# A change to a kernel

A Trainium2 kernel in raw Bass for eight cores. Each change is traced through the code before it is run; then its result is given, and at the end why.

## The inputs

From the reference program:

~~~python
D_MODEL = 4096
BATCH = 4
SEQ = 2048
DEPTH = 1
SGU_WIDTH = D_MODEL
SGU_GROUPS = 16
SGU_GROUP_DIM = SGU_WIDTH // SGU_GROUPS
CHUNK = 128
DIFF_HEADS = 16
DIFF_HEAD_DIM = D_MODEL // (2 * DIFF_HEADS)
DIFF_V_DIM = 2 * DIFF_HEAD_DIM
DIFF_QK_WIDTH = DIFF_HEADS * 2 * DIFF_HEAD_DIM
DIFF_WIDTH = DIFF_HEADS * DIFF_V_DIM
Q_BLOCK = 128
D_FF = 11008
CONV_WIDTH = 3
EPS = 1e-6
NEG_INF = -1e30
IN_SPLITS = (SGU_WIDTH, SGU_WIDTH, DIFF_QK_WIDTH, DIFF_QK_WIDTH, DIFF_WIDTH, SGU_WIDTH, DIFF_WIDTH)
IN_WIDTH = sum(IN_SPLITS)
kernel_name = "hybrid_sgu_diffattn_convffn_adaln"
def setup_inputs(seed: int = 0) -> dict:
    key = jax.random.key(seed)
    ks = jax.random.split(key, 24)
    L, D, F = DEPTH, D_MODEL, D_FF
    nrm = lambda k, shape, s: jax.random.normal(k, shape, jnp.float32) * s
    return {
        "x": nrm(ks[0], (BATCH, SEQ, D), 1.0),
        "c": nrm(ks[1], (BATCH, D), 1.0),
        "w_ada": nrm(ks[2], (L, D, 6 * D), 0.5 * D ** -0.5),
        "b_ada": nrm(ks[3], (L, 6 * D), 0.02),
        "norm1_g": 1.0 + nrm(ks[4], (L, D), 0.02),
        "norm2_g": 1.0 + nrm(ks[5], (L, D), 0.02),
        "w_in": nrm(ks[6], (L, D, IN_WIDTH), D ** -0.5),
        "sgu_norm_g": 1.0 + nrm(ks[7], (L, SGU_WIDTH), 0.02),
        "w_spatial": nrm(ks[8], (L, SGU_GROUPS, CHUNK, CHUNK), CHUNK ** -0.5),
        "b_spatial": 1.0 + nrm(ks[9], (L, SGU_GROUPS, CHUNK), 0.02),
        "q_norm_g": 1.0 + nrm(ks[10], (L, DIFF_HEAD_DIM), 0.02),
        "k_norm_g": 1.0 + nrm(ks[11], (L, DIFF_HEAD_DIM), 0.02),
        "lambda_q1": nrm(ks[12], (L, DIFF_HEAD_DIM), 0.1),
        "lambda_k1": nrm(ks[13], (L, DIFF_HEAD_DIM), 0.1),
        "lambda_q2": nrm(ks[14], (L, DIFF_HEAD_DIM), 0.1),
        "lambda_k2": nrm(ks[15], (L, DIFF_HEAD_DIM), 0.1),
        "subln_g": 1.0 + nrm(ks[16], (L, DIFF_V_DIM), 0.02),
        "w_out": nrm(ks[17], (L, D, D), D ** -0.5),
        "w_ff_up": nrm(ks[18], (L, D, 2 * F), D ** -0.5),
        "conv_w": nrm(ks[19], (L, CONV_WIDTH, 2 * F), CONV_WIDTH ** -0.5),
        "conv_b": nrm(ks[20], (L, 2 * F), 0.02),
        "w_ff_down": nrm(ks[21], (L, F, D), F ** -0.5),
    }
~~~

## The kernel

This version passes the check below. Parts that the changes do not touch are left out, as marked.

~~~python
import math
from contextlib import ExitStack
import numpy as np
import concourse.bass as bass
import concourse.mybir as mybir
from concourse.bass_utils import run_bass_kernel_spmd
F32 = mybir.dt.float32
BF16 = mybir.dt.bfloat16
I32 = mybir.dt.int32
AF = mybir.ActivationFunctionType
ALU = mybir.AluOpType
AX = mybir.AxisListType
# ... lines 13 to 16 left out
def tiles_of(n, tw):
    return [(t0, min(tw, n - t0)) for t0 in range(0, n, tw)]
def even_tiles(n, mx):
    k = -(-n // mx)
    out, t = [], 0
    for i in range(k):
        w = n // k + (1 if i < n % k else 0)
        out.append((t, w))
# ... lines 25 to 35 stand in the diff
        self.NALI = max([256] + [r.nali for r in self.roles])
        o, n = {}, 0
        for name, w in [("ali", self.NALI), ("subg", 256), ("cT", self.FC), ("bada", 6 * self.FC), ("n1g", self.FC), ("n2g", self.FC),
                        ("sgug", self.FC), ("qg", 1), ("kg", 1), ("lam", 4), ("eps", 1),
                        ("convw", 3 * 2 * self.FFC), ("convb", 2 * self.FFC)]:
            o[name] = (n, w)
            n += w
        self.coff, self.NCST = o, n
class Role:
    def __init__(self, c, half):
        self.half = half
        if half == 0:
            self.ctx, self.base, self.lt, self.qo, self.nq, self.no, self.halo = 0, 0, c.CUT, 0, c.CUT, c.CUT, 0
        else:
            self.ctx, self.base, self.lt = c.BASE, c.BASE, c.S - c.BASE
            self.halo = 2
            self.qo = c.CUT - 2 - c.BASE
            self.nq, self.no = c.S - c.CUT + 2, c.S - c.CUT
        self.lk = self.base + self.lt
        self.nkb = -(-self.lk // 128)
        self.lb0 = self.base // 128
        self.nlb = self.nkb - self.lb0
        self.qblocks = []
        for b in range(self.nlb):
            s, e = max(b * 128, self.qo), min(b * 128 + 128, self.lt)
            self.qblocks.append((self.lb0 + b, s - b * 128, e - s, s - self.qo))
        self.nali = c.H * self.nkb
        self.ltiles = even_tiles(self.lt, 512)
        self.qtiles = even_tiles(self.nq, 512)
        self.otiles = even_tiles(self.no, 512)
    def rows(self, kb):
        return min(128, self.lk - kb * 128)
class Sem:
    def __init__(self, h, name):
        self.h, self.name, self.count = h, name, 0
class SemPool:
    def __init__(self, nc, stack):
        self.nc, self.stack, self.h = nc, stack, []
# ... lines 74 to 77 left out
class Buf:
    __slots__ = ("name", "last_w", "readers", "over")
    def __init__(self, name, over=()):
        self.name, self.last_w, self.readers, self.over = name, None, {}, list(over)
class Op:
    __slots__ = ("eng", "fns", "deps", "sem", "val", "needs_sig", "is_dma", "idx")
class Prog:
    ENG = ("pe", "act", "dve", "pool", "sp")
    def __init__(self, pool):
        self.pool, self.nsem = pool, 0
        self.q = {e: [] for e in self.ENG}
        self.nops = 0
# ... lines 90 to 93 left out
    dsem = sem
    def op(self, eng, fns, reads=(), writes=(), dsem=None, deps=(), acc=False):
        if callable(fns):
            fns = [fns]
        o = Op()
        o.eng, o.fns, o.is_dma = eng, fns, dsem is not None
        o.sem = o.val = None
        o.needs_sig = False
        o.idx = self.nops
        self.nops += 1
        dd = {id(d): d for d in deps if d is not None}
        for b in reads:
            if b.last_w is not None:
                dd[id(b.last_w)] = b.last_w
        for b in writes:
            for ob in b.over:
                if ob.last_w is not None:
                    dd[id(ob.last_w)] = ob.last_w
                for r in ob.readers.values():
                    dd[id(r)] = r
            b.over = []
            if b.last_w is not None and not (acc and b.last_w.eng == eng and not b.last_w.is_dma):
                dd[id(b.last_w)] = b.last_w
            for r in b.readers.values():
                dd[id(r)] = r
        o.deps = list(dd.values())
        for d in o.deps:
            d.needs_sig = True
        key = ("dma", o.idx) if o.is_dma else eng
        for b in reads:
            b.readers[key] = o
        for b in writes:
            b.last_w = o
            b.readers = {}
        if o.is_dma:
            o.sem = dsem
            dsem.count += 16 * len(fns)
            o.val = dsem.count
            o.needs_sig = True
        self.q[eng].append(o)
        return o
# ... lines 135 to 169 left out
class Arena:
    def __init__(self, ap, lo, hi):
        self.ap, self.top, self.hi = ap, lo, hi
    def alloc(self, shape, dt):
        n = 1
        for s in shape[1:]:
            n *= s
        words = n if dt != BF16 else (n + 1) // 2
        off = self.top
        self.top += words
        assert self.top <= self.hi, f"arena overflow {self.top} > {self.hi}"
        v = self.ap[:, off:off + words]
        if dt != F32:
            v = v.bitcast(dt)[:, 0:n]
        if len(shape) == 3:
            v = v.rearrange("p (a b) -> p a b", a=shape[1])
        elif len(shape) == 4:
            v = v.rearrange("p (a b c) -> p a b c", a=shape[1], b=shape[2])
        return v
class Ring:
    def __init__(self, P, A, name, n, shape, dt, dma=False, over=(), views=None):
        self.v = views or [A.alloc(shape, dt) for _ in range(n)]
        self.b = [Buf(f"{name}{i}", over) for i in range(n)]
        self.s = [P.dsem(f"{name}{i}") for i in range(n)] if dma else None
        self.n, self.i = n, 0
    def next(self):
        k = self.i % self.n
        self.i += 1
        return k
class Front:
    def __init__(self, X, dst, Bd, src, tiles, A, nx):
        c, P = X.c, X.P
        self.X, self.dst, self.Bd, self.src, self.tiles, self.FC = X, dst, Bd, src, tiles, c.FC
        tw = max(w for _, w in tiles)
        n = sum(w for _, w in tiles)
        self.xin = Ring(P, A, "fx", nx, [128, tw], F32, dma=True)
        self.sq = Ring(P, A, "fsq", 2, [128, tw], F32)
        self.acc = A.alloc([128, n], F32)
        self.rsb = A.alloc([128, n], F32)
        self.rsT = A.alloc([128, -(-n // 128)], F32)
        nt = len(tiles)
        self.Bacc, self.Brsb, self.BrsT = ([Buf(f"f{k}{i}") for i in range(nt)] for k in "abt")
        self.bufs = self.xin.b + self.sq.b + self.Bacc + self.Brsb + self.BrsT
        self.todo = [(ti, fc) for ti in range(nt) for fc in range(c.FC)]
        self.got = []
# ... lines 215 to 218 left out
    def load(self, fc, a, w):
        k = self.xin.next()
        xv = self.xin.v[k][:, 0:w]
        self.X.P.op("sp", lambda e: e.dma_start(out=xv, in_=self.src[fc * 128:(fc + 1) * 128, a:a + w]), writes=[self.xin.b[k]], dsem=self.xin.s[k])
        return xv, self.xin.b[k]
    def raw(self, ti, fc):
        X, P = self.X, self.X.P
# ... lines 226 to 240 left out
    def roots(self, ti):
        X, P = self.X, self.X.P
        assert X.cur == LNEXP
        a, w = self.tiles[ti]
        D = X.c.D
# ... lines 246 to 258 left out
    def token_sum(self, ti, b, m, o, bk):
        X = self.X
        X.P.op("pe", lambda e: e.matmul(o, lhsT=self.acc[:, b:b + m], rhs=X.ones_f[:, 0:2], start=True, stop=True), reads=[self.Bacc[ti], X.Bones], writes=[X.Bps[bk]], acc=True)
    def invert(self, src, dst, m, bk, B):
        X, P = self.X, self.X.P
# ... lines 264 to 269 left out
    def final(self, ti, fc):
        X, P = self.X, self.X.P
# ... lines 272 to 279 left out
    def gen(self, fn, ti):
        for fc in range(self.FC):
            fn(ti, fc)
            yield
class Ctx:
    def __init__(self, c, r, P, T, arena, AW, ps):
        self.c, self.r, self.P, self.T, self.arena, self.AW, self.ps = c, r, P, T, arena, AW, ps
        self.Bps = [Buf(f"ps{i}") for i in range(8)]
        self.clk = 0.0
        self.delayed = []
        self.pend = set()
        self.bg = None
        self.bg_every = 1e9
        self.bg_last = 0.0
# ... lines 294 to 300 stand in the diff
            due = [d for d in self.delayed if d[0] <= self.clk]
            if not due:
                break
            d = min(due, key=lambda x: (x[0], x[1]))
# ... lines 305 to 309 left out
    def bg_step(self):
        try:
            next(self.bg)
# ... lines 313 to 339 left out
    def force(self, key):
        while key in self.pend:
            d = min(self.delayed, key=lambda x: (x[0], x[1]))
            self.delayed.remove(d)
            self.done(d)
# ... lines 345 to 363 left out
    def mm(self, bk, out, pairs, reads, ncols, sub=4):
        n = len(pairs)
        self.busy.add(bk)
        for s in range(0, n, sub):
            fns = [(lambda e, l=l, rr=rr, i=i: e.matmul(out, lhsT=l, rhs=rr, start=(i == 0), stop=(i == n - 1)))
# ... lines 369 to 373 left out
    def cc(self, name, i=0, w=1):
        o, _ = self.c.coff[name]
        return self.cst[:, o + i:o + i + w]
    def setup(self):
        c, r, P, T = self.c, self.r, self.P, self.T
        FC = c.FC
        AW = self.AW
# ... lines 381 to 402 left out
        P.op("sp", lambda e: e.dma_start(out=self.cst, in_=T["cst"]), writes=[self.Bcst], dsem=P.dsem("cst"))
        idt = P.dsem("id")
        P.op("sp", [lambda e: e.dma_start(out=self.ident, in_=T["msk"][:, 0, :]),
                    lambda e: e.dma_start(out=self.tri, in_=T["msk"][:, 1, :])], writes=[self.Bid], dsem=idt)
# ... lines 407 to 434 left out
    def w_issue(self, now):
        P = self.P
        while self.issued < len(self.stream):
# ... lines 438 to 442 left out
            P.op("pool", lambda e, dst=dst, src=src: e.dma_start(out=dst.rearrange("p a b -> p (a b)"), in_=src),
                 writes=[self.wr.b[k]], dsem=self.wr.s[k])
# ... lines 445 to 447 left out
        self.slot_of, self.before = [], []
# ... lines 449 to 469 left out
        c, P = self.c, self.P
# ... lines 471 to 487 left out
    def fill(self, dst, Bd, src, t0, tiles, A, over, AX1, over1, AX2, over2):
        c, P = self.c, self.P
        FC, D = c.FC, c.D
# ... lines 491 to 494 left out
        acc = A.alloc([128, tw_max], F32); Bacc = Buf("acc", over)
        rs = [A.alloc([128, w], F32) for _, w in tiles]
        Brs = [Buf(f"rs{i}", over) for i in range(len(tiles))]
        def load(xin, ti, fc):
# ... lines 499 to 501 left out
            P.op("sp", lambda e: e.dma_start(out=xv, in_=src[fc * 128:(fc + 1) * 128, t0 + a:t0 + a + w]), writes=[xin.b[k]], dsem=xin.s[k])
# ... lines 503 to 524 left out
        def steps(fn, xin):
# ... lines 526 to 538 left out
    def norm_epi(self, bk, o, w, gname, dst, Bdst, after=None, key=None):
        P = self.P
        sqb = self.sqb
# ... lines 542 to 566 left out
    def gemm_t(self, wv, wb, hb, Bh, htiles, lt, epi, span=None):
        lo, hi = span or (0, lt)
# ... lines 569 to 575 left out
    def mixer(self):
        c, r, P, T = self.c, self.r, self.P, self.T
        D, H, FC = c.D, c.H, c.FC
        W = lambda kind, h: T["w_in"][kind * (D // 256) + h]
        OU, OVA, OQ, OK, OVB, OGA, OGB = range(7)
        LT, NQ = r.lt, r.nq
        hloc = Arena(self.arena, self.R2, self.R1).alloc([128, FC, LT], BF16)
        A1 = Arena(self.arena, self.R1, self.WR0)
        ada_late = [self.ada_unit(part, p) for part in (2, 3, 4, 5) for p in range(D // 256)]
        hold = min(6, len(ada_late))
        ada_hold = ada_late[len(ada_late) - hold:]
        ada_late = ada_late[:len(ada_late) - hold]
# ... lines 588 to 594 stand in the diff
        else:
            n0, src = r.ctx, T["x_ctx"]
            hx = A1.alloc([128, FC, n0], BF16)
            AF1 = Arena(self.arena, self.R2, self.R1)
        tiles0 = tiles_of(n0, 384)
        NT = len(tiles0)
        B0 = [Buf(f"h{i}") for i in range(NT)]
        fr = Front(self, hx, B0, src, tiles0, AF1, 12)
        st = Ring(P, A1, "st", 4 if r.half else 12, [128, 512 if r.half else 256], BF16, dma=True)
        for k in range(3, 5):
            self.wr.v.append(AF1.alloc([128, FC, 256], BF16))
            self.wr.b.append(Buf(f"w{k}"))
            self.wr.s.append(P.dsem(f"w{k}"))
        over1 = fr.bufs + st.b + self.wr.b[3:]
# ... lines 609 to 615 left out
        units = [scale_unit(p, u) for p, u in enumerate(scale)]
        def v_raw(h, wv, wb, span):
            def epi(b, m, bk, o):
                ti = b * 128 // 384
                self.force(("rs", ti))
# ... lines 621 to 627 stand in the diff
                self.bg_drain()
                if ti + 1 < NT:
                    self.bg_set(fr.gen(fr.raw, ti + 1), 0.85 * ng * -(-w // 128) * blk)
                for h, (wv, wb) in enumerate(held):
                    v_raw(h, wv, wb, (a, a + w))
        def v_last(held):
            P.op("dve", lambda e: e.tensor_copy(out=self.shb, in_=self.modT[:, 0:FC]), reads=[self.Bmod[0]], writes=[self.Bshb])
            fr.again()
            for ti, (a, w) in enumerate(tiles0):
                for i, (wv, wb) in enumerate(held):
                    v_raw(H - ng + i, wv, wb, (a, a + w))
# ... lines 639 to 653 left out
        else:
# ... lines 655 to 657 left out
            Bh = [Buf(f"h{i}", gone) for i in range(len(ftiles))]
            self.sqb = Ring(P, A1, "sqb", 2, [128, 512], BF16)
            self.rq = Ring(P, A1, "rq", 1, [128, 512], F32)
            q1, q2 = self.fill(hloc, Bh, T["x_loc"], 0, ftiles, A1, [], Arena(self.arena, self.R2, self.R1), gone,
                               Arena(self.arena, self.WR0 + 2 * self.SW, self.MID), [self.wr.b[2]])
            for b in Bh:
# ... lines 664 to 670 stand in the diff
                    x()
                    yield
            def k_ctx(h, wv, wb, tiles):
                def epi(l, t0, w, bk, o):
# ... lines 675 to 681 stand in the diff
                for ti, t in enumerate(tiles0):
                    if ti == NT - 1:
                        self.bg_drain()
                    for h, (wv, wb) in enumerate(held):
                        k_ctx(h, wv, wb, [t])
                if H > nk:
                    span = (H - nk) * 2 * FC * sum(w / 2.4 + 2.5 for _, w in ctt)
                    self.bg_set(fill_gen(), span * 0.9 / len(fills))
            nk = min(2, ng)
            units += self.together([(W(OK, h), None, 2, None, 2) for h in range(nk)], k_first)
            for h in range(nk, H):
                units.append((W(OK, h), lambda wv, wb, h=h: k_ctx(h, wv, wb, ctt), 2, None, 2))
# ... lines 694 to 707 stand in the diff
                dv = self.vst.v[k][0:m, :]
# ... lines 709 to 715 stand in the diff
                if ti == len(ftiles) - 1:
                    self.bg_drain()
                if ti == 0:
                    va_bufs()
                for h, (wv, wb) in enumerate(held):
                    va(h, wv, wb, (a, a + w))
# ... lines 722 to 725 left out
        for h in range(h0, H):
            def cva(wv, wb, h=h):
# ... lines 728 to 732 left out
                if h == H - 1:
                    self.tab(LNEXP)
                    P.op("dve", lambda e: e.tensor_reduce(out=self.sst, in_=self.ssq, axis=AX.X, op=ALU.add), reads=[self.Bssq], writes=[self.Brv])
                    P.op("act", lambda e: e.activation(out=self.sst, in_=self.sst, func=AF.Ln, bias=self.cc("eps"), scale=1.0 / D),
                         reads=[self.Bcst], writes=[self.Brv])
                    P.op("act", lambda e: e.activation(out=self.rvA, in_=self.sst, func=AF.Exp, scale=-0.5), writes=[self.Brv])
            if r.half == 1 and h < 2:
                units.append((W(OVA, h), cva, 2 if h == 0 else (2,), None, 0 if h else 2))
            else:
                seq.append((W(OVA, h), cva, True))
        hd = {}
# ... lines 744 to 779 stand in the diff
            k = h % 2
            KT, V = hd["KT"], hd["V"]
# ... lines 782 to 795 stand in the diff
            for l in range(2):
                self.mm(bk, o[:, l:l + 1], [(wv[:, kc, l * 128:(l + 1) * 128], self.shb[:, kc:kc + 1]) for kc in range(FC)], [wb, self.Bshb], 1, sub=FC)
            bv, dg = self.bv.v[0], self.dg.v[0]
            P.op("dve", lambda e: e.tensor_copy(out=bv, in_=o), reads=[self.Bps[bk]], writes=[self.bv.b[0]])
            for l in range(2):
                P.op("dve", lambda e, l=l: e.tensor_scalar_mul(out=dg[:, l, :], in0=self.ident, scalar1=bv[:, l:l + 1]), reads=[self.bv.b[0], self.Bid], writes=[self.dg.b[0]], acc=True)
            def spread():
                b2 = self.bank()
                o2 = self.ps[:, b2 * 512:b2 * 512 + 256]
                P.op("pe", lambda e: e.matmul(o2, lhsT=self.ones_f, rhs=dg.rearrange("p a b -> p (a b)"), start=True, stop=True), reads=[self.dg.b[0], self.Bones], writes=[self.Bps[b2]])
                P.op("dve", lambda e: e.tensor_scalar_mul(out=self.bl.v[h % 2], in0=o2, scalar1=self.omlam), reads=[self.Bps[b2], self.Blam], writes=[self.bl.b[h % 2]])
                if r.half == 1:
                    P.op("dve", lambda e: e.tensor_copy(out=self.vb.v[0], in_=o2), reads=[self.Bps[b2]], writes=[self.vb.b[0]])
            self.later(2000, spread, ["bias"])
        def load_sgu(h):
            m = r.rows(r.nkb - 1)
            full = r.nlb if m == 128 else r.nlb - 1
# ... lines 813 to 819 stand in the diff
        for j, (g, o, w, q0) in enumerate(r.qblocks):
            if w == 128 and groups and len(groups[-1]) < 4 and r.qblocks[groups[-1][0]][2] == 128:
                groups[-1].append(j)
            else:
                groups.append([j])
        def sgu_items(h):
            wsT = self.wsT
            P.op("dve", lambda e: e.tensor_tensor(out=wsT.v[0], in0=wsT.v[0], in1=self.tri, op=ALU.mult), reads=[self.Bid], writes=[wsT.b[0]])
            for j in range(r.nlb):
                m = r.rows(r.lb0 + j)
                P.op("dve", lambda e, j=j, m=m: e.tensor_scalar_mul(out=self.wsj.v[j][0:m, :], in0=wsT.v[0][0:m, :], scalar1=self.rvA[0:m, j:j + 1]),
# ... lines 831 to 836 left out
        def sgu_group(h, js, e2):
            nb = len(js)
            g, o, w, q0 = r.qblocks[js[0]]
            bk = self.bank()
            pv = self.ps[:, bk * 512:bk * 512 + nb * w]
            fns = []
            for i, j in enumerate(js):
                m = r.rows(r.lb0 + j)
                fns.append(lambda e, i=i, j=j, m=m: e.matmul(pv[:, i * w:(i + 1) * w], lhsT=hd["vA"].v[0][0:m, j, e2 * 128:(e2 + 1) * 128],
                                                             rhs=self.wsj.v[j][0:m, o:o + w], start=True, stop=True))
            P.op("pe", fns, reads=[hd["vA"].b[0]] + [self.wsj.b[j] for j in js], writes=[self.Bps[bk]])
            mx = self.mix.next()
            mv = self.mix.v[mx][:, 0:nb * w]
            P.op("dve", lambda e: e.scalar_tensor_tensor(out=mv.rearrange("p (a b) -> p a b", a=nb), in0=pv.rearrange("p (a b) -> p a b", a=nb),
                                                         scalar=self.cc("sgug", 2 * h + e2), in1=self.bsp.v[0][:, None, o:o + w].to_broadcast([128, nb, w]),
                                                         op0=ALU.mult, op1=ALU.add), reads=[self.Bps[bk], self.bsp.b[0], self.Bcst], writes=[self.mix.b[mx]])
            sl = slice(q0, q0 + nb * w)
            P.op("dve", lambda e: e.tensor_tensor(out=mv, in0=mv, in1=hd["u"].v[0][:, e2, sl], op=ALU.mult), reads=[hd["u"].b[0]], writes=[self.mix.b[mx]])
            P.op("dve", lambda e: e.tensor_tensor(out=hd["yA"].v[0][:, e2, sl], in0=mv, in1=hd["gA"].v[0][:, e2, sl], op=ALU.mult),
                 reads=[hd["gA"].b[0], self.mix.b[mx]], writes=[hd["yA"].b[0]], acc=True)
        steps = [(j, kb) for j, q in enumerate(r.qblocks) for kb in range(q[0] + 1)]
        def attn_items(h):
            k = h % 2
            KT, V, QT = hd["KT"].v[k], hd["V"].v[k], hd["QT"].v[k]
            BK, BV, BQ = hd["KT"].b[k], hd["V"].b[k], hd["QT"].b[k]
            pts = {}
            def scores(i):
                if i >= len(steps):
                    return
# ... lines 866 to 882 stand in the diff
                         reads=[self.Bid], writes=[self.pT.b[pt]])
            def values(i):
                j, kb = steps[i]
                g, o, w, q0 = r.qblocks[j]
                m = r.rows(kb)
                pt = pts.pop(i)
                P.op("pe", [(lambda e, cm=cm: e.matmul(self.ps[0:w, (6 + cm) * 512:(6 + cm) * 512 + 257], lhsT=self.pT.v[pt][0:m, cm * w:(cm + 1) * w],
                                                       rhs=V[0:m, kb, 0:257], start=(kb == 0), stop=(kb == g))) for cm in range(2)],
                     reads=[BV, self.pT.b[pt]], writes=[self.Bps[6], self.Bps[7]], acc=True)
                if kb == g:
                    tail(j)
            def tail(j):
                g, o, w, q0 = r.qblocks[j]
                O = self.ps[0:w, 6 * 512:8 * 512].rearrange("p (a b) -> p a b", a=2)
                ri = self.rl.next()
                rl, Brl = self.rl.v[ri][0:w, :], self.rl.b[ri]
                P.op("dve", lambda e: e.reciprocal(out=rl[:, 0:2].rearrange("p (a b) -> p a b", a=2), in_=O[:, :, 256:257]), reads=[self.Bps[6], self.Bps[7]], writes=[Brl])
                oi = self.oo.next()
                ov, Bo = self.oo.v[oi][0:w, :], self.oo.b[oi]
                P.op("dve", lambda e: e.scalar_tensor_tensor(out=ov, in0=O[:, 0, 0:256], scalar=rl[:, 0:1], in1=self.bl.v[h % 2][0:w, :], op0=ALU.mult, op1=ALU.add),
                     reads=[self.Bps[6], Brl, self.bl.b[h % 2]], writes=[Bo])
                P.op("dve", lambda e: e.tensor_tensor(out=rl[:, 1:2], in0=rl[:, 1:2], in1=self.neglam[0:w, :], op=ALU.mult), reads=[self.Blam], writes=[Brl])
                P.op("dve", lambda e: e.scalar_tensor_tensor(out=ov, in0=O[:, 1, 0:256], scalar=rl[:, 1:2], in1=ov, op0=ALU.mult, op1=ALU.add),
                     reads=[self.Bps[7], Brl], writes=[Bo])
# ... lines 907 to 914 left out
                def turn():
                    bk = self.bank()
                    tv = self.ps[:, bk * 512:bk * 512 + 128].bitcast(BF16).rearrange("p (a b) -> p a b", a=2)
                    P.op("pe", [(lambda e, e2=e2: e.transpose(tv[:, e2, 0:w], nv[:, e2 * 128:(e2 + 1) * 128], self.ident[0:w, 0:w])) for e2 in range(2)],
                         reads=[self.on.b[ni], self.Bid], writes=[self.Bps[bk]])
                    t2 = self.tmp.next()
                    t3 = self.tmp.v[t2].rearrange("p (a b) -> p a b", a=2)[:, :, 0:w]
                    P.op("dve", lambda e: e.tensor_tensor(out=t3, in0=tv[:, :, 0:w], in1=hd["gB"].v[0][:, :, q0:q0 + w], op=ALU.mult),
                         reads=[self.Bps[bk], hd["gB"].b[0]], writes=[self.tmp.b[t2]])
                    yv = hd["yA"].v[0][:, :, q0:q0 + w]
                    P.op("dve", lambda e: e.tensor_tensor(out=yv, in0=t3, in1=yv, op=ALU.add), reads=[self.tmp.b[t2]], writes=[hd["yA"].b[0]])
# ... lines 926 to 938 stand in the diff
        self.By = [Buf(f"ys{h}") for h in range(H)]
# ... lines 940 to 951 stand in the diff
                    self.tab(LNEXP)
                    self.bg_set(bg_items(h - 1), win * 0.94 / nitems)
                def epi(l, t0, w, bk, o):
                    self.norm_epi(bk, o, w, "kg", hd["KT"].v[k][:, l, r.base + t0:r.base + t0 + w], hd["KT"].b[k])
                self.gemm_f(wv, wb, hloc, Bh, ftiles, 0, r.ltiles, epi)
            def cq(wv, wb, h=h, k=k):
                def epi(l, t0, w, bk, o):
                    self.norm_epi(bk, o, w, "qg", hd["QT"].v[k][:, l, t0:t0 + w], hd["QT"].b[k])
# ... lines 960 to 1003 left out
        for i, u in enumerate(ada_hold):
            def pre(i=i):
                if i == 0:
                    self.flush()
                    last_begin()
                    self.load_y(0, H - 1)
                last_steps(nn)()
            units.append((u[0], u[1], 3, pre, 2))
        def last_flush():
            for _ in self.last:
                self.tick(700)
# ... lines 1015 to 1020 stand in the diff
    def load_y(self, h0, h1):
        c, r, P = self.c, self.r, self.P
        if h0 == 0:
            self.hy = Arena(self.arena, self.R2, self.R1).alloc([128, c.FC, r.nq], BF16)
            self.Bhy = [Buf(f"hy{h}", self.hloc_buf if h == 0 else []) for h in range(c.H)]
        for h in range(h0, h1):
            assert self.By[h].last_w is not None
            P.op("sp", lambda e, h=h: e.dma_start(out=self.hy[:, 2 * h:2 * h + 2, :], in_=self.T["y_s"][h][:, :, 0:r.nq]),
                 reads=[self.By[h]], writes=[self.Bhy[h]], deps=self.hy_deps(), dsem=P.dsem(f"hy{h}"))
# ... lines 1030 to 1034 left out
    def out_proj(self):
        c, r, P, T = self.c, self.r, self.P, self.T
        FC, D, NQ = c.FC, c.D, r.nq
# ... lines 1038 to 1040 left out
        def bufs():
            A = Arena(self.arena, self.R1 + FC * NQ // 2, self.WR0)
            tw = max(w for _, w in r.qtiles)
# ... lines 1044 to 1054 left out
        def load_x(cc, ti):
# ... lines 1056 to 1058 left out
            P.op("sp", lambda e: e.dma_start(out=xv, in_=T["x_loc"][cc * 128:(cc + 1) * 128, r.qo + t0:r.qo + t0 + w]), writes=[xx["x"].b[xi]], dsem=xx["x"].s[xi])
            return xi, xv, xx["x"].b[xi]
        def block(wv, wb, l, cc, ti, t0, w):
# ... lines 1062 to 1068 left out
            for h in range(c.H):
                fns = [(lambda e, kc=kc: e.matmul(o, lhsT=wv[:, kc, l * 128:(l + 1) * 128], rhs=self.hy[:, kc, t0:t0 + w], start=(kc == 0), stop=(kc == FC - 1)))
# ... lines 1071 to 1076 left out
            P.op("sp", lambda e: e.dma_start(out=T["x1_s"][cc * 128:(cc + 1) * 128, t0:t0 + w], in_=xv), reads=[xb], writes=[Bx1[cc][ti]], dsem=xx["x"].s[xi])
# ... lines 1078 to 1104 left out
    def norm2_bufs(self, xx):
        c, r, P, T = self.c, self.r, self.P, self.T
        FC, D, NQ = c.FC, c.D, r.nq
        self.h2 = Arena(self.arena, self.R1, self.WR0).alloc([128, FC, NQ], BF16)
        self.Bh2 = [Buf(f"h2_{i}", self.head_all) for i in range(len(r.qtiles))]
        tw = max(w for _, w in r.qtiles)
        A = Arena(self.arena, self.WR0 + 2 * self.SW, self.MID)
# ... lines 1112 to 1121 left out
        def load(ti, t0, w, fc):
            k = xr.next()
            xv = xr.v[k][:, 0:w]
            P.op("sp", lambda e: e.dma_start(out=xv, in_=T["x1_s"][fc * 128:(fc + 1) * 128, t0:t0 + w]), reads=[self.Bx1[fc][ti]], writes=[xr.b[k]], dsem=xr.s[k])
# ... lines 1126 to 1131 left out
        def steps(ti):
# ... lines 1133 to 1148 left out
    def up_proj(self):
        c, r, P, T = self.c, self.r, self.P, self.T
        FC, FFC, NQ, NO = c.FC, c.FFC, r.nq, r.no
# ... lines 1152 to 1155 left out
        lo, hi = self.SMALL, self.R1
# ... lines 1157 to 1162 left out
        def bufs():
            A = Arena(self.arena, hi - tail_words, hi)
# ... lines 1165 to 1208 left out
        def rest(ch, dsts):
# ... lines 1210 to 1216 left out
            else:
                ks = bb["st"].next()
                P.op("dve", lambda e: e.tensor_tensor(out=bb["st"].v[ks], in0=sg.v[0], in1=cv.v[0], op=ALU.mult), reads=[sg.b[0], cv.b[0]], writes=[bb["st"].b[ks]])
                P.op("sp", lambda e: e.dma_start(out=T["act_s"][ch][:, 0:NO], in_=bb["st"].v[ks]), reads=[bb["st"].b[ks]], writes=[self.Bas[ch]], dsem=bb["st"].s[ks])
# ... lines 1221 to 1240 left out
    def down(self):
        c, r, P, T = self.c, self.r, self.P, self.T
        FC, FFC, NO = c.FC, c.FFC, r.no
        self.nbank = 8
        tw = max(w for _, w in r.otiles)
        KG = 11
        lo = self.SMALL
        top = lo + FFC * NO // 2
        regs = [(self.R1 - self.tail_words, self.R1, self.up_bufs + self.up_over), (self.R1, self.R1 + FC * r.nq // 2, self.Bh2),
                (self.R1 + FC * r.nq // 2, self.WR0, self.head_all + self.x_bufs),
                (self.MID, self.AW, [self.Bcst, self.Bones, self.Bid, self.Bsc, self.Brv])]
# ... lines 1252 to 1263 stand in the diff
        for ch in range(FFC):
            kind = (ch in self.pre, tuple(id(b) for b in chunk_bufs(ch, ch + 1)))
            if runs and runs[-1][2] == kind and ch - runs[-1][0] < KG:
                runs[-1][1] = ch + 1
# ... lines 1268 to 1279 left out
        for a, b, _ in runs:
# ... lines 1281 to 1283 left out
            P.op("sp", lambda e, a=a, b=b: e.dma_start(out=self.hb6[:, a:b, :], in_=T["act_s"][a:b].rearrange("k p t -> p k t")[:, :, 0:NO]),
                 reads=[self.Bas[x] for x in range(a, b)], writes=[self.Bpre[x] for x in range(a, b)], deps=deps, dsem=P.dsem(f"al{i}"))
# ... lines 1286 to 1295 left out
        def load_w(k, cc, a, b):
            P.op("pool", lambda e: e.dma_start(out=w6.v[k][:, 0:b - a, :], in_=T["w_down"][cc][:, a:b, :]), writes=[w6.b[k]], dsem=w6.s[k])
        outs = []
        def load_x(cc, t0, w):
            xi = xin.next()
            P.op("sp", lambda e: e.dma_start(out=xin.v[xi][:, 0:w], in_=T["x1_s"][cc * 128:(cc + 1) * 128, r.halo + t0:r.halo + t0 + w]),
                 reads=self.Bx1[cc], writes=[xin.b[xi]], dsem=xin.s[xi])
# ... lines 1303 to 1309 left out
        def store(cc, t0, w, bk, xi):
# ... lines 1311 to 1313 left out
            outs.append(P.op("sp", lambda e: e.dma_start(out=T["outT"][cc * 128:(cc + 1) * 128, t0:t0 + w], in_=xv), reads=[xin.b[xi]], dsem=xin.s[xi]))
# ... lines 1315 to 1336 left out
def build(cfg):
    c = cfg
    D, H, S, F, FC, FFC = c.D, c.H, c.S, c.F, c.FC, c.FFC
# ... lines 1340 to 1342 left out
    NLB = max(r.nlb for r in c.roles)
    NQM = max(r.nq for r in c.roles)
    T = {
# ... lines 1346 to 1357 left out
    with ExitStack() as st:
        AW = 53184
        arena_t = st.enter_context(nc.sbuf_tensor("arena", [128, AW], F32))
        ps_t = st.enter_context(nc.psum_tensor("ps", [128, 4096], F32))
# ... lines 1362 to 1374 left out
        with nc.Block() as block:
            @block.tensor
            def _(e):
                both("pe", e)
            @block.scalar
            def _(e):
                both("act", e)
            @block.vector
            def _(e):
                both("dve", e)
            @block.gpsimd
            def _(e):
                both("pool", e)
            @block.sync
            def _(e):
                both("sp", e)
    return nc
def shared_inputs(cfg, inp):
    c = cfg
    D, H, F, FC, FFC = c.D, c.H, c.F, c.FC, c.FFC
# ... lines 1395 to 1409 left out
def host_inputs(cfg, inp, core):
# ... lines 1411 to 1413 left out
    FC, FFC = c.FC, c.FFC
# ... lines 1415 to 1435 left out
    ali = np.zeros((128, r.nali), np.float64)
# ... lines 1437 to 1442 left out
def assemble(cfg, results):
    c = cfg
    out = np.zeros((c.B, c.S, c.D), np.float32)
    for core, res in enumerate(results):
        b, half = core // 2, core % 2
        lo, hi = (0, c.CUT) if half == 0 else (c.CUT, c.S)
# ... lines 1449 to 1461 left out
~~~

## The check

Each version is built for the chip and then run in the instruction-level simulator with its race detector on. The run must end, and the outputs must be finite and agree with the reference within bounds. A version can fail by a data race, a semaphore race, a deadlock, NaN or inf, wrong values, a read of memory that it has not written, or a refusal by the build. The simulator fills memory that was never written with NaN and refuses most reads of bytes that still belong to an earlier tile. The race detector takes semaphore waits and drains, with what follows from them, as order. Queue order serves between TensorE's matmuls and transposes, except in the row-tile case below; on another engine it does not order a compute instruction's write after an earlier compute instruction's read, whatever the distance. It also counts as data races, when nothing orders them, two engines on one PSUM bank and 32-partition quadrant, reads included; two matmuls from different row tiles of one tiling mode into one bank and quadrant; and two Pool instructions in which different Q7 cores both read or both write the same 16 partitions, the cores being counted from each operand's start partition. A wait on an engine's compute instruction covers its earlier compute instructions. Most reads of SBUF or PSUM bytes last written under another tensor's name are refused, padding included.

## Change 1, to the kernel above

~~~diff
--- before.py
+++ after.py
@@ -25,11 +25,11 @@
         t += w
     return out
 class Cfg:
-    def __init__(self, D=4096, H=16, S=2048, F=11008, B=4, CUT=1120):
+    def __init__(self, D=4096, H=16, S=2048, F=11008, B=4, CUT=1128):
         self.D, self.H, self.S, self.F, self.B, self.CUT = D, H, S, F, B, CUT
         self.FC, self.FFC = D // 128, F // 128
         self.BASE = CUT // 128 * 128
-        assert D == 256 * H and (CUT - self.BASE) % 32 == 0 and CUT > self.BASE
+        assert D == 256 * H and CUT % 2 == 0 and CUT > self.BASE
         self.LMAX = max(CUT, S - self.BASE)
         self.NOMAX = max(CUT, S - CUT)
         self.roles = [Role(self, 0), Role(self, 1)]
@@ -294,7 +294,7 @@
         self.bank_i = 0
         self.bank_use = [-1] * 8
         self.busy = set()
-        self.nbank = 4
+        self.nbank = 8
     def tick(self, ns):
         self.clk += ns
         while True:
@@ -588,7 +588,7 @@
         NP = D // 256
         scale, shift = [self.ada_unit(1, p) for p in range(NP)], [self.ada_unit(0, p) for p in range(NP)]
         ng = 3 if H >= 8 else 1
-        Bvs = [Buf(f"vcs{h}") for h in range(H)]
+        Bvs = [[Buf(f"vcs{h}_{b}") for b in range(-(-r.lk // 128))] for h in range(H)]
         if r.half == 0:
             n0, hx, src = LT, hloc, T["x_loc"]
             AF1 = A1
@@ -621,7 +621,7 @@
                 k = self.take(st)
                 dv = st.v[k][0:m, 0:256]
                 P.op("dve", lambda e: e.tensor_scalar_mul(out=dv, in0=o, scalar1=fr.rsT[0:m, b:b + 1]), reads=[self.Bps[bk], fr.BrsT[ti]], writes=[st.b[k]])
-                P.op("sp", lambda e: e.dma_start(out=T["vc_s"][h][0:m, b, :], in_=dv), reads=[st.b[k]], writes=[Bvs[h]], dsem=st.s[k])
+                P.op("sp", lambda e: e.dma_start(out=T["vc_s"][h][0:m, b, :], in_=dv), reads=[st.b[k]], writes=[Bvs[h][b]], dsem=st.s[k])
             self.gemm_t(wv, wb, hx, B0, tiles0, n0, epi, span)
         def v_first(held):
             for ti, (a, w) in enumerate(tiles0):
@@ -664,7 +664,7 @@
                 b.over += self.fill_bufs
             over1 += self.fill_bufs + Bc + self.sqb.b + self.rq.b
             ctt = even_tiles(r.ctx, 512)
-            Bks = [Buf(f"kcs{h}") for h in range(H)]
+            Bks = [{} for h in range(H)]
             fills = q1 + q2
             def fill_gen():
                 for x in fills:
@@ -675,7 +675,7 @@
                     k = self.take(st)
                     dv = st.v[k][:, 0:w]
                     def after():
-                        P.op("sp", lambda e: e.dma_start(out=T["kc_s"][h][:, l, t0:t0 + w], in_=dv), reads=[st.b[k]], writes=[Bks[h]], dsem=st.s[k])
+                        P.op("sp", lambda e: e.dma_start(out=T["kc_s"][h][:, l, t0:t0 + w], in_=dv), reads=[st.b[k]], writes=[Bks[h].setdefault((l, t0), Buf(f"kcs{h}_{l}_{t0}"))], dsem=st.s[k])
                     self.norm_epi(bk, o, w, "kg", dv, st.b[k], after, (id(st), k))
                 self.gemm_f(wv, wb, hctx, Bc, ctiles, 0, tiles, epi)
             def k_first(held):
@@ -694,14 +694,16 @@
         def va_bufs():
             self.force("norm")
             A = A1 if r.half == 0 else Arena(self.arena, self.R1, self.WR0)
+            self.va_lo = A.top
             ov = [] if r.half == 0 else over1
             self.vst = Ring(P, A, "vst", 12, [128, 256], BF16, dma=True, over=ov)
             self.junk = A.alloc([128, 256], BF16); self.Bjunk = Buf("junk", ov)
             self.ssq = A.alloc([128, r.nlb, H], F32); self.Bssq = Buf("ssq", ov)
             self.sst = A.alloc([128, r.nlb], F32)
+            self.va_hi = A.top
             P.op("dve", lambda e: e.memset(self.ssq, 1.0), writes=[self.Bssq])
             self.tab("gelu_and_others")
-        Bva = [Buf(f"vas{h}") for h in range(H)]
+        Bva = [[Buf(f"vas{h}_{b}") for b in range(r.nlb)] for h in range(H)]
         def va(h, wv, wb, span):
             def epi(b, m, bk, o):
                 k = self.vst.next()
@@ -709,7 +711,7 @@
                 P.op("act", lambda e: e.activation(out=dv, in_=o, func=AF.Gelu), reads=[self.Bps[bk]], writes=[self.vst.b[k]])
                 P.op("act", lambda e: e.activation(out=self.junk[0:m, :], in_=dv, func=AF.Square, accum_out=self.ssq[0:m, b, h:h + 1]),
                      reads=[self.vst.b[k]], writes=[self.Bjunk, self.Bssq])
-                P.op("sp", lambda e: e.dma_start(out=T["vA_s"][h][0:m, b, :], in_=dv), reads=[self.vst.b[k]], writes=[Bva[h]], dsem=self.vst.s[k])
+                P.op("sp", lambda e: e.dma_start(out=T["vA_s"][h][0:m, b, :], in_=dv), reads=[self.vst.b[k]], writes=[Bva[h][b]], dsem=self.vst.s[k])
             self.gemm_t(wv, wb, hloc, Bh, ftiles, LT, epi, span)
         def va_first(held):
             for ti, (a, w) in enumerate(ftiles):
@@ -744,36 +746,42 @@
         def head_bufs():
             va = self.vst.b + [self.Bjunk, self.Bssq, self.Brv]
             A = Arena(self.arena, self.R1, self.WR0)
-            ov = over1 + va
             LK, NKB, NLB = r.lk, r.nkb, r.nlb
-            hd["KT"] = Ring(P, A, "KT", 2, [128, 2, LK], BF16, over=ov)
-            hd["V"] = Ring(P, A, "V", 2, [128, NKB, 258], BF16, over=ov)
-            hd["QT"] = Ring(P, A, "QT", 2, [128, 2, NQ], BF16, over=ov)
-            hd["gB"] = Ring(P, A, "gB", 1, [128, 2, NQ], BF16, over=ov)
-            hd["gA"] = Ring(P, A, "gA", 1, [128, 2, NQ], BF16, over=ov)
-            hd["u"] = Ring(P, A, "u", 1, [128, 2, NQ], BF16, over=ov)
-            hd["yA"] = Ring(P, A, "yA", 1, [128, 2, NQ], BF16, dma=True, over=ov)
-            hd["vA"] = Ring(P, A, "vA", 1, [128, NLB, 256], BF16, dma=True, over=ov)
-            self.pT = Ring(P, A, "pT", 4, [128, 256], BF16, over=ov)
+            def ring(*a, **k):
+                lo = A.top
+                q = Ring(P, A, *a, **k)
+                for b in q.b:
+                    b.over = over1 + (va if lo < self.va_hi and self.va_lo < A.top else [])
+                return q
             tm = max(w for _, w in r.ltiles + r.qtiles)
-            self.sqb = Ring(P, A, "sqb", 2, [128, tm], BF16, over=ov)
-            self.rq = Ring(P, A, "rq", 2, [128, tm], F32, over=ov)
-            self.oo = Ring(P, A, "oo", 2, [128, 256], F32, over=ov)
-            self.on = Ring(P, A, "on", 3, [128, 256], BF16, over=ov)
-            self.tmp = Ring(P, A, "tmp", 2, [128, 256], F32, over=ov)
-            self.wsj = Ring(P, A, "wsj", NLB, [128, 128], BF16, over=ov)
-            self.mix = Ring(P, A, "mix", 2, [128, 512], F32, over=ov)
-            self.wsT = Ring(P, A, "wsT", 1, [128, 128], F32, dma=True, over=ov)
-            self.bsp = Ring(P, A, "bsp", 1, [128, 128], F32, dma=True, over=ov)
-            self.rl = Ring(P, A, "rl", 3, [128, 4], F32, over=ov)
+            hd["gB"] = ring("gB", 1, [128, 2, NQ], BF16)
+            hd["gA"] = ring("gA", 1, [128, 2, NQ], BF16)
+            hd["u"] = ring("u", 1, [128, 2, NQ], BF16)
+            hd["yA"] = ring("yA", 1, [128, 2, NQ], BF16, dma=True)
+            hd["vA"] = ring("vA", 1, [128, NLB, 256], BF16, dma=True)
+            hd["KT"] = ring("KT", 2, [128, 2, LK], BF16)
+            hd["V"] = ring("V", 2, [128, NKB, 258], BF16)
+            hd["QT"] = ring("QT", 2, [128, 2, NQ], BF16)
+            self.pT = ring("pT", 4, [128, 256], BF16)
+            self.sqb = ring("sqb", 2, [128, tm], BF16)
+            self.rq = ring("rq", 2, [128, tm], F32)
+            self.oo = ring("oo", 2, [128, 256], F32)
+            self.on = ring("on", 3, [128, 256], BF16)
+            self.tmp = ring("tmp", 2, [128, 256], F32)
+            self.wsj = ring("wsj", NLB, [128, 128], BF16)
+            self.mix = ring("mix", 2, [128, 512], F32)
+            self.wsT = ring("wsT", 1, [128, 128], F32, dma=True)
+            self.bsp = ring("bsp", 1, [128, 128], F32, dma=True)
+            self.rl = ring("rl", 3, [128, 4], F32)
+            self.bl = ring("bl", 2, [128, 256], F32)
+            self.vb = ring("vb", 1, [128, 256], F32)
+            self.dg = ring("dg", 1, [128, 2, 128], F32)
+            self.bv = ring("bv", 1, [128, 2], F32)
             self.s_kv = [P.dsem("kv0"), P.dsem("kv1")]
-            self.bl = Ring(P, A, "bl", 2, [128, 256], F32, over=ov)
-            self.vb = Ring(P, A, "vb", 1, [128, 256], F32, over=ov)
-            self.dg = Ring(P, A, "dg", 1, [128, 2, 128], F32, over=ov)
-            self.bv = Ring(P, A, "bv", 1, [128, 2], F32, over=ov)
             self.head_all = [b for v in hd.values() for b in v.b]
             for q in (self.pT, self.sqb, self.rq, self.oo, self.on, self.tmp, self.wsj, self.mix, self.wsT, self.bsp, self.rl, self.bl, self.vb, self.dg, self.bv):
                 self.head_all += q.b
+            self.Bsc4 = [Buf(f"sc{i}", [self.Bps[4 + i // 2]]) for i in range(4)]
             for k in range(2):
                 P.op("dve", lambda e, k=k: e.memset(hd["V"].v[k][:, :, 256:257], 1.0), writes=[hd["V"].b[k]])
         def load_head(h):
@@ -782,14 +790,14 @@
             if r.half == 1:
                 P.op("sp", [lambda e: e.dma_start(out=KT.v[k][:, :, 0:r.ctx], in_=T["kc_s"][h]),
                             lambda e: e.dma_start(out=V.v[k][:, 0:r.lb0, 0:256], in_=T["vc_s"][h][:, 0:r.lb0, :])],
-                     reads=[Bks[h], Bvs[h]], writes=[KT.b[k], V.b[k]], dsem=self.s_kv[k])
+                     reads=list(Bks[h].values()) + Bvs[h], writes=[KT.b[k], V.b[k]], dsem=self.s_kv[k])
                 return
             m = r.rows(r.nkb - 1)
             full = r.nkb if m == 128 else r.nkb - 1
             fns = [lambda e: e.dma_start(out=V.v[k][:, 0:full, 0:256], in_=T["vc_s"][h][:, 0:full, :])]
             if full < r.nkb:
                 fns.append(lambda e: e.dma_start(out=V.v[k][0:m, full, 0:256], in_=T["vc_s"][h][0:m, full, :]))
-            P.op("sp", fns, reads=[Bvs[h]], writes=[V.b[k]], dsem=self.s_kv[k])
+            P.op("sp", fns, reads=Bvs[h], writes=[V.b[k]], dsem=self.s_kv[k])
         def v_bias(h, wv, wb):
             bk = self.bank()
             o = self.ps[:, bk * 512:bk * 512 + 2]
@@ -813,7 +821,7 @@
             fns = [lambda e: e.dma_start(out=hd["vA"].v[0][:, 0:full, :], in_=T["vA_s"][h][:, 0:full, :])]
             if full < r.nlb:
                 fns.append(lambda e: e.dma_start(out=hd["vA"].v[0][0:m, full, :], in_=T["vA_s"][h][0:m, full, :]))
-            P.op("sp", fns, reads=[Bva[h]], writes=[hd["vA"].b[0]], dsem=hd["vA"].s[0])
+            P.op("sp", fns, reads=Bva[h], writes=[hd["vA"].b[0]], dsem=hd["vA"].s[0])
             P.op("sp", lambda e: e.dma_start(out=self.wsT.v[0], in_=T["wsT"][h]), writes=[self.wsT.b[0]], dsem=self.wsT.s[0])
             P.op("sp", lambda e: e.dma_start(out=self.bsp.v[0], in_=T["bsp"][h:h + 1, :].to_broadcast([128, 128])), writes=[self.bsp.b[0]], dsem=self.bsp.s[0])
         groups = []
@@ -866,17 +874,17 @@
                 j, kb = steps[i]
                 g, o, w, q0 = r.qblocks[j]
                 m = r.rows(kb)
-                sb = 4 + i % 2
+                sb = i % 4
                 assert self.cur == LNEXP
-                sv = self.ps[0:m, sb * 512:sb * 512 + 2 * w]
+                sv = self.ps[0:m, 2048 + sb * 256:2048 + sb * 256 + 2 * w]
                 P.op("pe", [(lambda e, cm=cm: e.matmul(sv[:, cm * w:(cm + 1) * w], lhsT=KT[:, cm, kb * 128:kb * 128 + m], rhs=QT[:, cm, q0:q0 + w],
-                                                       start=True, stop=True)) for cm in range(2)], reads=[BK, BQ], writes=[self.Bps[sb]])
+                                                       start=True, stop=True)) for cm in range(2)], reads=[BK, BQ], writes=[self.Bsc4[sb]])
                 pt = self.pT.next()
                 pts[i] = pt
                 pv = self.pT.v[pt][0:m, 0:2 * w]
                 ai = h * r.nkb + g - kb
                 P.op("act", lambda e: e.activation(out=pv, in_=sv, func=AF.Exp, bias=self.cc("ali", ai)[0:m, :], scale=128.0 ** -0.5),
-                     reads=[self.Bps[sb], self.Bcst], writes=[self.pT.b[pt]])
+                     reads=[self.Bsc4[sb], self.Bcst], writes=[self.pT.b[pt]])
                 if kb == g:
                     p3 = pv.rearrange("p (a b) -> p a b", a=2)
                     P.op("dve", lambda e: e.tensor_tensor(out=p3, in0=p3, in1=self.tri[0:m, None, o:o + w].to_broadcast([m, 2, w]), op=ALU.mult),
@@ -926,13 +934,12 @@
                     if j == len(r.qblocks) - 1:
                         P.op("sp", lambda e: e.dma_start(out=T["y_s"][h][:, :, 0:NQ], in_=hd["yA"].v[0]), reads=[hd["yA"].b[0]], writes=[self.By[h]], dsem=hd["yA"].s[0])
                 self.later(4500, turn, [(id(self.on), ni), "head"])
-            scores(0)
-            yield
-            scores(1)
-            yield
+            for i in range(3):
+                scores(i)
+                yield
             for i in range(len(steps)):
                 values(i)
-                scores(i + 2)
+                scores(i + 3)
                 yield
                 if steps[i][1] == r.qblocks[steps[i][0]][0]:
                     yield
@@ -940,12 +947,15 @@
         def bg_items(h):
             yield from sgu_items(h)
             yield from attn_items(h)
-        nitems = len(steps) + len(r.qblocks) + 3 + 2 * len(groups)
+        nitems = len(steps) + len(r.qblocks) + 4 + 2 * len(groups)
         win = FC * (2 * sum(w / 2.4 + 2.5 for _, w in r.ltiles) + 2 * sum(w / 2.4 + 2.5 for _, w in r.qtiles) + (r.nlb if r.half else 0) * (256 / 2.4 + 2.5))
         for h in range(H):
             k = h % 2
             def ck(wv, wb, h=h, k=k):
                 if h == 0:
+                    self.nbank = 4
+                    for b in range(4, 8):
+                        self.force(("ps", b))
                     head_bufs()
                 load_head(h)
                 if h > 0:
@@ -1015,6 +1025,8 @@
             self.flush()
             self.load_y(H - 1, H)
             self.nbank = 8
+            for i in range(2):
+                self.Bps[4 + i].over += self.Bsc4[2 * i:2 * i + 2]
         self.hloc_buf = Bh
         self.last_flush = last_flush
         return units
@@ -1252,12 +1264,13 @@
         regs += [(self.WR0 + k * self.SW, self.WR0 + (k + 1) * self.SW, [self.wr.b[k]]) for k in range(3)]
         def dead(x, y):
             return [b for (p, q, bs) in regs if p < y and x < q for b in bs]
-        A = Arena(self.arena, max(top, self.AW - (4 * KG * 64 + 5 * tw)), self.AW)
+        nx = min(5, (self.AW - top - 4 * KG * 64) // tw)
+        A = Arena(self.arena, max(top, self.AW - (4 * KG * 64 + nx * tw)), self.AW)
         w6 = Ring(P, A, "w6", 4, [128, KG, 128], BF16, dma=True)
         for k in range(4):
             w6.b[k].over = dead(A.top - (4 - k) * KG * 64, A.top - (3 - k) * KG * 64)
         x0 = A.top
-        xin = Ring(P, A, "x6", 5, [128, tw], F32, dma=True, over=dead(x0, self.AW))
+        xin = Ring(P, A, "x6", nx, [128, tw], F32, dma=True, over=dead(x0, self.AW))
         def chunk_bufs(a, b):
             return dead(lo + a * NO // 2, lo + b * NO // 2)
         runs = []
~~~

### Trace

1. The hunks in order.
 - `Cfg`: `CUT` 1120 to 1128, and the assert is relaxed to even. All widths from `lt`, `nq`, `no` move.
 - `nbank` starts at 8 instead of 4.
 - `Bvs`, `Bks`, `Bva`: one Buf per DRAM block instead of one per head, with the stores and loads following.
 - `va_bufs`: records `va_lo`, `va_hi`.
 - `head_bufs`: rings reordered, `over` narrowed by address; new `Bsc4`, four Bufs over `Bps[4]` and `Bps[5]`.
 - `scores`: slot `i % 4`, 256 words each, from PSUM word 2048.
 - `attn_items`: three scores ahead; `nitems` counts one more.
 - `ck`, h = 0: `nbank = 4`, forces banks 4 to 7. `last_flush`: `Bps[4]`, `Bps[5]` get `Bsc4` as `over`.
 - `down`: `nx` computed instead of 5.

2. Shapes with `CUT=1128`. BASE = 8*128 = 1024. Role 0: lt = nq = no = 1128, nkb = 9, last rows 104. Role 1: lt = 1024, qo = 1128-2-1024 = 102, nq = 922, no = 920. Its first query block is o = 102, w = 26, and the rest are w = 128. Does an odd start partition arise? `o` indexes free columns in `self.tri[0:m, None, o:o + w]` and `wsj[...][0:m, o:o + w]`. Outputs start at partition 0 (`self.ps[0:w, ...]`). bf16 arena sizes use even counts: 32*922/2 = 14752 and 86*1128/2 = 48504 words. No operand becomes misaligned in the printed lines.

3. Space in `down`. For role 0, tw goes from 374 to 376 (1128/3). The old code fitted five slots: with top = SMALL + 48160, 53184 - 48160 - 2816 = 2208 words less SMALL had to hold 1870, so SMALL is at most 338. Now 53184 - 48504 - 2816 = 1864 words less SMALL, at least 1526, and 4*376 = 1504. So `nx` is 4 and it fits by at least 22 words (88 bytes). The head arena grows by 16 words for KT, 16 for QT and 32 for gB, gA, u and yA in role 0; its ends are in left-out lines, so that total cannot be formed.

4. Does splitting `Bvs`, `Bva`, `Bks` lose an order? A store of block b writes `Bvs[h][b]`; the load reads the whole list `Bvs[h]`. Each store is its own DMA op, so every last writer is waited for. Blocks without a writer have `last_w` None and add nothing. For `Bks`, `setdefault((l, t0), ...)` makes one Buf per stored tile, and the load takes `list(Bks[h].values())` when it is called. The remaining question is whether each deferred `after` has run by then; for head 0, `head_bufs` precedes the load and the flushing lines are partly left out. Nothing printed shows a store later than its load.

5. Are the narrowed `over` lists enough? `lo < self.va_hi and self.va_lo < A.top` is interval overlap in arena words, and both `A` objects index the same arena. A ring touching the va range gets `va`. `b.over` is replaced by a fresh list per Buf, and `over1` remains on all. In role 1 va starts at R1 too, so the first rings get it. This closes on the overlap test.

6. Does `nbank = 8` collide with attention banks? Banks 4 to 7 serve as ordinary banks until `ck` at h = 0, which sets 4, forces `("ps", b)` for 4 to 7, then calls `head_bufs`. `Bsc4[i]` has `over` `Bps[4 + i // 2]`. At its first write, `op` takes that Buf's `last_w` and readers, so old epilogue reads are waited for. Banks 6 and 7 still go through `Bps[6]`, `Bps[7]`. The handover back in `last_flush` adds both halves. These handovers close.

7. Score slots by hand. The address is `2048 + sb * 256` words, and a bank is 512 words. sb 0: words 2048 to 2303, bank 4. sb 1: 2304 to 2559, bank 4. sb 2 and 3: bank 5. The width 2*w is at most 256, so no slot overflows. The bytes are disjoint, but two slots share a bank on the same partitions 0 to m-1, hence the same quadrants. The old code had one step per bank (`sb = 4 + i % 2`) guarded by `Bps[sb]`.

8. Do the flags hurt? Each score matmul is `start=True, stop=True`, alone on its columns. Clearing written bits on the neighbour does not alter its data, and no group is open there. Values are safe from this.

9. What orders `scores(1)` on PE against the Exp of step 0 on ACT? `scores(0)`: PE writes `Bsc4[0]`, then ACT reads `reads=[self.Bsc4[sb], self.Bcst]` from bank 4. After a `yield`, `scores(1)` has `reads=[BK, BQ], writes=[self.Bsc4[sb]]` with sb = 1. In head 0 its dependencies are KT and QT writers and, once, old accesses to bank 4 through `over`. The Exp of step 0 is a reader of `Bsc4[0]`, not of `Bsc4[1]` or `Bps[4]`. So PE writes bank 4 with no wait on the Exp reading bank 4.

10. Could the wait for values close it in the middle? At i = 4, `values(4)` waits for pT of step 4, then `scores(7)` writes sb 3, bank 5. Its neighbour sb 2 holds step 6, whose Exp is later in the ACT queue than that of step 4, so the wait does not cover it. `Bsc4[3]` waits only for Exp of step 3. At i = 5, `scores(8)` writes sb 0; neighbour sb 1 holds step 5, already awaited by `values(5)`. So every odd step is exposed and every even one is covered. The last steps behave alike.

11. Could foreground work supply the order by chance? A wait on a later ACT instruction would cover the Exp. For role 0, `win` is about 32*4*1128/2.4, near 60 µs, and `nitems` is 45 + 9 + 4 + 2*3 = 64, so items come each 0.9 µs. One K or Q tile of 376 columns takes 32*159 ns, about 5 µs, so ACT epilogues come only every five or six items. Between most neighbouring items PE runs only projection matmuls in pieces of `sub=4`, into a bank already obtained. Over 16 heads many odd steps have no such wait. The emission lines of `Prog` are left out, but they work from `deps`, which lack this edge.

12. The Trainium skill's PSUM page states that TensorE writing and ScalarE reading one bank and quadrant at once raises a collision, disjoint columns included, and that guarding must be by bank and quadrant. The check counts such an unordered pair as a data race.

13. Forecast: the shape, space, DRAM and handover places hold as far as printed. The half-bank score slots leave PE writes and ACT Exp reads of banks 4 and 5 unordered, beginning with steps 0 and 1 of head 0. That is structural rather than a matter of timing, and should be reported first, as a PSUM bank conflict.

Verdict before the run: it fails with a data race (chance of passing: 4 in 100).

### Result

The version failed with a data race.

~~~text
PsumBankConflict: PSUM bank conflict (core 0): Activation READ(ps) and the earlier PE WRITE(ps) both use PSUM bank 4, partitions 0-31, and nothing orders them: the earlier instruction is PE instruction #13221 and engine Activation is only synchronized with PE instructions through #13215.
Prior Instruction I-77219 :  PE Matmult out=[dt.float32@ps_set+2432:[[4096, 128], [1, 128]]] in=[dt.bfloat16@arena_set+58360:[[106368, 128], [1, 128]], dt.bfloat16@arena_set+49076:[[106368, 128], [1, 128]]] start_tensor_calc=True stop_tensor_calc=True tile_size=(128, 128) tile_position=(0, 0)  update:S[s99]++1
Current Instruction I-142161 : ACT Activation out=[dt.bfloat16@arena_set+61616:[[106368, 128], [1, 256]]] in=[dt.float32@ps_set+2048:[[4096, 128], [1, 256]], dt.float32@arena_set+51193:[[53184, 128], [1, 1]], 0.08838834764831845, 0] func=ActivationFunctionType.Exp  update:S[s100]++1
~~~

## Trying a fix

Step 9 found it: PE's write at word 2432 is slot 1, `cm=1`; Activation's read at 2048 is slot 0, both bank 4. Exp waits only through PE #13215, not #13221. Repair: consecutive steps alternate banks, and each score also writes its bank-mate's Buf, awaiting that Exp.

~~~diff
--- before.py
+++ after.py
@@ -782,5 +782,5 @@
             for q in (self.pT, self.sqb, self.rq, self.oo, self.on, self.tmp, self.wsj, self.mix, self.wsT, self.bsp, self.rl, self.bl, self.vb, self.dg, self.bv):
                 self.head_all += q.b
-            self.Bsc4 = [Buf(f"sc{i}", [self.Bps[4 + i // 2]]) for i in range(4)]
+            self.Bsc4 = [Buf(f"sc{i}", [self.Bps[4 + i % 2]]) for i in range(4)]
             for k in range(2):
                 P.op("dve", lambda e, k=k: e.memset(hd["V"].v[k][:, :, 256:257], 1.0), writes=[hd["V"].b[k]])
@@ -877,7 +877,8 @@
                 sb = i % 4
                 assert self.cur == LNEXP
-                sv = self.ps[0:m, 2048 + sb * 256:2048 + sb * 256 + 2 * w]
+                so = 2048 + (sb % 2) * 512 + (sb // 2) * 256
+                sv = self.ps[0:m, so:so + 2 * w]
                 P.op("pe", [(lambda e, cm=cm: e.matmul(sv[:, cm * w:(cm + 1) * w], lhsT=KT[:, cm, kb * 128:kb * 128 + m], rhs=QT[:, cm, q0:q0 + w],
-                                                       start=True, stop=True)) for cm in range(2)], reads=[BK, BQ], writes=[self.Bsc4[sb]])
+                                                       start=True, stop=True)) for cm in range(2)], reads=[BK, BQ], writes=[self.Bsc4[sb], self.Bsc4[sb ^ 2]])
                 pt = self.pT.next()
                 pts[i] = pt
@@ -1027,5 +1028,5 @@
             self.nbank = 8
             for i in range(2):
-                self.Bps[4 + i].over += self.Bsc4[2 * i:2 * i + 2]
+                self.Bps[4 + i].over += self.Bsc4[i::2]
         self.hloc_buf = Bh
         self.last_flush = last_flush
~~~

Score i now waits for the Exp of step i - 2, the last reader of its bank, and both handovers follow the new mapping. That Exp depends only on an earlier PE instruction, so no cycle arises. Four slots, three scores ahead and all space totals stay. The remaining risk is a second fault the first one hid: the 104-row and 26-column tiles of `CUT=1128`, the narrowed `over` lists, or a deferred store later than its load. Chance of passing: 77 in 100.

The patched version passed the check.

The run confirms that ordering by bank removes the conflict, with no second fault behind it; the patched version was not run on a chip. The patch cures the fault. It gives up writing one half of a bank while Exp reads the other; four slots and three scores ahead stay, but, as before the change, each score waits for the Exp two steps back, so at most two scores are unread at a time. In the forecast, "depends only on an earlier PE instruction" is false: that Exp also waits for the last writer of `Bcst` and, through `pT`, for DVE's mask. No cycle follows. No other printed place needs mending.

## Why change 1 failed

The rule that decides is the check's own: two engines on one PSUM bank and quadrant need an order, whichever columns they touch. Before the change, `sb = 4 + i % 2` with `Bps[sb]` gave one step per bank, so the Buf covered it. The Trainium skill's PSUM page says such a collision raises `PSUM_COLLISION` and that colliding reads mostly get wrong data, so a chip is exposed too whenever the two overlap.

The trace in hindsight. Steps 7 and 9 decided it, and step 10 showed it recurs. Recounted: 45 steps, 64 items, about 61 µs window, 898 ns per item, 5.1 µs per 376-column tile; and `nx` is 4, with 22 words spare at the bound 338. Step 1's "All widths from `lt`, `nq`, `no` move" is too broad: role 1 keeps `lt` at 1024, since `BASE` stays 1024. One count is short: step 3, "grows by 16 words for KT, 16 for QT and 32 for gB, gA, u and yA"; `tm` also goes from 374 to 376, adding 2 words for `sqb` and 4 for `rq`, 70 in all. Step 13's steps 0 and 1 are borne out: the two matmul inputs lie 58360 - 49076 = 9284 elements apart, which is the distance 9156 from `KT` to `QT` in the new `head_bufs` order plus 128, and the Exp writes at 61616, which is then `pT` slot 0. Together with slot 1 of bank 4 that fits only query block 1 with key block 0, which is step 1, beside the Exp of step 0. Head 0 is likely, since heads 4, 8 and 12 use the same `KT`, `QT` and `pT` slots. The pass of the patched version settles the head space and deferred stores of steps 3 and 4, which rested on left-out lines, in the simulator.

To carry over. When a change packs more slots into a PSUM bank, check that something still orders every two accesses by different engines to the same bank and quadrant, reads included, since disjoint columns do not separate them.
